# A change to a kernel

A Trainium2 kernel in raw Bass. Each change is traced through the code before it is run; then its result is given, and at the end why.

## The inputs

From the reference program:

~~~python
D_MODEL = 1024
BATCH = 1
SEQ = 256
DEPTH = 2
N_MIXERS = 4
D_FF = 2816
EPS = 1e-6
S5_GROUP = 16
S5_GROUPS = D_MODEL // S5_GROUP
S5_STATE = 64
DT_MIN = 1e-3
DT_MAX = 1e-1
CONV_W = 31
GM_CHUNK = 128
GM_E = 2 * D_MODEL
GM_HEADS = 8
HEAD_DIM = 64
AT_HEADS = D_MODEL // HEAD_DIM
PATTERNS = ((128, 1), (512, 4), (2048, 16))
N_PATTERNS = len(PATTERNS)
BLOCK = 128
NUM_BUCKETS = 32
MAX_DISTANCE = 2048
N_A_LAYERS = DEPTH // 2
N_B_LAYERS = DEPTH - N_A_LAYERS
ALPHA = (2.0 * DEPTH) ** 0.25
BETA = (8.0 * DEPTH) ** -0.25
LN_EPS = 1e-5
NEG_INF = -1e30
RET_HEADS = 4
RET_QK_DIM = D_MODEL // RET_HEADS
RET_V_DIM = 2 * D_MODEL // RET_HEADS
RET_CHUNK = 128
RET_IN = 2 * RET_HEADS * RET_QK_DIM + 2 * RET_HEADS * RET_V_DIM
NSA_HEADS = 16
NSA_GROUPS = 4
NSA_REP = NSA_HEADS // NSA_GROUPS
NSA_HEAD_DIM = D_MODEL // NSA_HEADS
N_BRANCH = 3
CMP_STRIDE = 16
CMP_LEN = 2 * CMP_STRIDE
CMP_HIDDEN = 256
SLC_BLOCK = 64
SLC_TOPK = 16
WINDOW = 512
Q_BLOCK = 128
PEER_HEADS = 8
def setup_inputs(seed=0):
    out = dict(first_inputs(seed))
    for name, value in second_inputs(seed + 1).items():
        if name != "x":
            out[name + "_2"] = value
    return out
def setup_inputs(seed=0):
    import zlib
    import numpy as np
    out = dict(_drawn_inputs(seed))
    spreads = {}
    factors = {'s5_a_re': 200.0,
     's5_b_glu': 8.0,
     'cv_b_in': 6.198,
     'cv_dw_b': 3.854,
     'cv_ln_b': 6.541,
     'cv_b_out': 4.499,
     'ada_b_2': 3.247,
     'kv_ada_b_2': 29.218,
     'cmp_pe_2': 8.0,
     'cmp_b1_2': 64.0,
     's5_a_im': 15.884,
     's5_log_dt': 15.933,
     's5_b_re': 23.762,
     's5_b_im': 24.406,
     's5_c_re': 23.658,
     's5_c_im': 24.693}
    for name, (base, spread) in spreads.items():
        noise = np.random.default_rng([zlib.crc32(name.encode()), seed]).standard_normal(out[name].shape)
        drawn = base * np.exp(spread * noise) if base else spread * noise
        out[name] = jnp.asarray(drawn.astype(out[name].dtype))
    for name, factor in factors.items():
        out[name] = (out[name] * factor).astype(out[name].dtype)
    return out
~~~

## The kernel

This version passes the check below. Parts that the changes do not touch are left out, as marked.

~~~python
from contextlib import ExitStack, contextmanager, nullcontext
import numpy as np
import concourse.bass as bass
from concourse import mybir
ALU = mybir.AluOpType
ACT = mybir.ActivationFunctionType
AX = mybir.AxisListType
F32 = mybir.dt.float32
F32R = mybir.dt.float32r
U32 = mybir.dt.uint32
I32 = mybir.dt.int32
P = 128
D = 1024
KC = D // P
# ... lines 15 to 17 left out
TILE = 1024
RING = 4
HALVES = 4
HALF = TILE // 2
# ... lines 22 to 26 left out
RH, RDK, RDV = 4, 256, 512
# ... lines 28 to 31 left out
PH, PK, PTOP = 8, 128, 16
ON_VECTOR, ON_GPSIMD, ON_SCALAR = (0, 1), (2,), (3,)
HELD = 40
EXTRA = 17
KEPT = HELD + EXTRA
# ... lines 37 to 43 stand in the diff
HELD_EXP = 28
STATE, GH = 64, 16
# ... lines 46 to 49 left out
MOD_ROWS = 16
# ... lines 51 to 66 left out
class Ring:
    def __init__(self, k, total):
        self.k, self.total = k, total
        self.landed = [k.nc.alloc_semaphore(f"landed{j}") for j in range(RING)]
        self.hi_done = k.nc.alloc_semaphore("hi_done")
        self.lo_done = k.nc.alloc_semaphore("lo_done")
        self.used = k.nc.alloc_semaphore("used")
# ... lines 74 to 76 left out
        first = self.next
        self.next += n
        return first
    def part(self, n, half, lo):
        return self.k.parts[:, (2 * n + half) % HALVES, lo, :]
    def raw(self, n, half):
        return self.k.ring[:, n % RING, half * HALF:(half + 1) * HALF]
    def wait_split(self, pe, n, half, i=0):
        pe.wait_ge(self.lo_done, 2 * n + half + 1 + 2 * RING * i)
    def wait_used(self, eng, n, more=0):
        eng.wait_ge(self.used, 2 * n + 2 + 2 * more)
    def split_hi(self, act, n, i=0, halves=(0, 1)):
        act.wait_ge(self.landed[n % RING], 16 * (n // RING + 1) + 16 * i)
        for half in halves:
            if not known(i) or n >= 2:
                act.wait_ge(self.used, 2 * n + half - HALVES + 1 + 2 * RING * i)
            act.activation(self.part(n, half, 0), self.raw(n, half), ACT.Copy).then_inc(self.hi_done, 1)
    def split_lo(self, v, n, i=0, halves=(0, 1)):
        for half in halves:
            v.wait_ge(self.hi_done, 2 * n + half + 1 + 2 * RING * i)
            v.tensor_tensor(self.part(n, half, 1), self.raw(n, half), self.part(n, half, 0).bitcast(F32),
                            ALU.subtract).then_inc(self.lo_done, 1)
    def lo_parts(self, eng, first, begin, end):
        if begin:
            eng.wait_ge(self.lo_done, 2 * (first + begin))
# ... lines 102 to 104 left out
    def stream(self, sp, early=(), late=()):
# ... lines 106 to 110 left out
        def load(n, i=0):
            if not known(i) or n >= RING:
                sp.wait_ge(self.lo_done, 2 * (n - RING) + 2 + 2 * RING * i)
            sp.dma_start(self.k.ring[:, n % RING, :], self.k.dram["wts"][n + i * RING]).then_inc(self.landed[n % RING], 16)
# ... lines 115 to 135 left out
def stage(k, names):
# ... lines 137 to 142 left out
        def _(pool):
            pool.drain()
    numbers = sorted(x.num for x in sems.values())
    begin = 0
    for at in range(1, len(numbers) + 1):
# ... lines 148 to 174 left out
        first = full * unroll
    else:
        first = unroll
# ... lines 178 to 180 left out
    at = COLS[name]
    return k.cols[:, at + i:at + i + 1] if known(i) else k.cols[:, bass.ds(i + at, 1)]
def bc(ap, shape):
    return ap.broadcast_to(shape)
# ... lines 185 to 187 left out
        def _(sp):
            k.w.stream(sp)
        @block.tensor
        def _(pe):
            for c2 in range(KC // 2):
                for c in (2 * c2, 2 * c2 + 1):
                    for tt in range(TT):
                        at = (c % 2) * T + tt * P
                        last = pe.transpose(k.ps[:, 4 + c2, at:at + P], src[:, tt, c * P:(c + 1) * P], k.ident[:, :])
                last.then_inc(s["turned"], 1)
        two = lambda ap: ap.rearrange("p (c t) -> p c t", c=2)
        @block.scalar
        def _(act):
            for c2 in range(KC // 2):
                act.wait_ge(s["turned"], c2 + 1)
                act.activation(k.hT[:, 0, 2 * c2:2 * c2 + 2, :], two(k.ps[:, 4 + c2, :]), ACT.Copy).then_inc(s["hi"], 1)
        @block.vector
        def _(v):
            for c2 in range(KC // 2):
                v.wait_ge(s["hi"], c2 + 1)
                v.tensor_tensor(k.hT[:, 1, 2 * c2:2 * c2 + 2, :], two(k.ps[:, 4 + c2, :]),
                                k.hT[:, 0, 2 * c2:2 * c2 + 2, :].bitcast(F32), ALU.subtract)
# ... lines 210 to 213 left out
        def _(sp):
            k.w.stream(sp)
        @block.scalar
        def _(act):
            for h in range(2):
                c = slice(h * n // 2, (h + 1) * n // 2)
                act.activation(dst[0][:, c], src[:, c], ACT.Copy).then_inc(s["hi"], 1)
        @block.vector
        def _(v):
            for h in range(2):
                c = slice(h * n // 2, (h + 1) * n // 2)
                v.wait_ge(s["hi"], h + 1)
                v.tensor_tensor(dst[1][:, c], src[:, c], dst[0][:, c].bitcast(F32), ALU.subtract)
def part(k, lo, n, m):
    return k.hT[:, lo, :, :].rearrange("p c t -> p (c t)")[:, 0:n * m].rearrange("p (c t) -> p c t", c=n)
def products(pe, out, a, b, start, stop):
    for x, y in ((0, 0), (0, 1), (1, 0)):
        last = pe.matmul(out, a(x), b(y), start=start and x + y == 0, stop=stop and x == 1)
    return last
class LastNorm:
    def __init__(self, k, gate, ln_g, ln_b, out):
        self.k, self.gate, self.ln_g, self.ln_b, self.out = k, gate, ln_g, ln_b, out
    def leave(self, s, block, last):
        k, gate, ln_g, ln_b, out = self.k, self.gate, self.ln_g, self.ln_b, self.out
        leaving = Leaving(k, s, last)
# ... lines 239 to 244 left out
        def _(sp):
            sp.dma_start(k.row[:, 0, :], k.dram["rows"][ROWS[ln_g]]).then_inc(s["g_in"], 16)
            sp.dma_start(k.row[:, 1, :], k.dram["rows"][ROWS[ln_b]]).then_inc(s["b_in"], 16)
            for n, (tt, cols) in enumerate(pieces):
                sp.wait_ge(s["l_normed"], n + 1)
                sp.dma_start(rows[:, tt, cols], k.x[:, tt, cols]).then_inc(s["out_done"], 16)
            sp.wait_ge(s["out_done"], 16 * len(pieces))
        @block.scalar
        def _(act):
            for tt in range(TT):
                act.wait_ge(s["l_moments"], tt + 1)
                act.activation(root(tt), aggr(tt)[:, 1:2], ACT.Sqrt, bias=k.eps[:, 2:3]).then_inc(s["l_rooted"], 1)
        @block.vector
        def _(v):
# ... lines 259 to 280 left out
            def finish(tt, cols):
                v.scalar_tensor_tensor(k.x[:, tt, cols], k.tmp[:, tt, cols], inverse(tt), k.row[:, 1, cols],
                                       ALU.mult, ALU.add).then_inc(s["l_normed"], 1)
# ... lines 284 to 298 left out
LEAVE_SEMS = (" rows_in l_biased l_squared l_bias l_gained l_rooted l_updated l_xsquared l_xbias l_xrooted l_normed"
              " l_moments l_inverse l_dve g_in b_in out_done")
class Leaving:
    def __init__(self, k, s, last):
        self.k, self.s, self.last = k, s, last
    def ready(self, eng, tt, half):
        if tt == 0:
            eng.wait_ge(self.s["rows_in"], half + 1)
        else:
            eng.wait_ge(self.k.w.used, 2 * self.last + half + 1)
    def warm(self, pe, n):
        k = self.k
        for j in range(n):
            pe.matmul(k.ps[:, 6, :], k.gatedT[:, 0, 0, 0:P], k.gatedT[:, 0, :, :].rearrange("p a n -> p (a n)"),
                      start=True, stop=True)
class PostNorm:
    def __init__(self, k, s, leaving, coef, biased=False):
        self.k, self.s, self.leaving, self.coef, self.biased = k, s, leaving, coef, biased
    def at(self, n):
        return self.k.stat[:, n:n + 1]
# ... lines 319 to 359 left out
class Entry:
# ... lines 361 to 365 left out
    def turned(self, kc):
        return self.k.ps[:, self.bank[kc], (kc % 2) * T:(kc % 2) * T + T]
    def leave(self, s, block, last):
        k = self.k
        self.left = True
        leaving = Leaving(k, s, last)
        norm = PostNorm(k, s, leaving, self.coef, self.bias)
        at = norm.at
# ... lines 374 to 379 stand in the diff
                           accum_out=at(10)).then_inc(s["l_xsquared"], 1)
            act.wait_ge(s["l_xsquared"], 1)
# ... lines 382 to 390 left out
        def _(v):
# ... lines 392 to 395 left out
            norm.gains(v, 1)
# ... lines 397 to 412 stand in the diff
        @block.scalar
        def _(act):
            for n in range(done, 2):
                k.w.split_hi(act, first + n)
            for kc in range(KC):
                act.wait_ge(s["e_turned"], self.banks(kc))
                act.activation(k.hT[:, 0, kc, :], self.turned(kc), ACT.Copy, scale=col(k, "norm_pre", pre * KC + kc)).then_inc(s["e_hi"], 1)
        @block.vector
        def _(v):
            st = Steps(v, s["e_dve"])
# ... lines 423 to 434 stand in the diff
                if self.of_bank(kc) == kc + 1:
                    last.then_inc(s["e_turned"], 1)
# ... lines 437 to 440 left out
    def enter(self, s, block, first, done):
# ... lines 442 to 451 left out
        turned = lambda kc: k.ps[:, bank[kc], (kc % 2) * T:(kc % 2) * T + T]
# ... lines 453 to 455 left out
        def _(act):
# ... lines 457 to 476 left out
            for kc in range(KC):
                act.wait_ge(s["e_turned"], banks(kc))
                act.activation(k.hT[:, 0, kc, :], turned(kc), ACT.Copy, scale=col(k, "norm_pre", pre * KC + kc)).then_inc(s["e_hi"], 1)
        @block.vector
        def _(v):
# ... lines 482 to 509 left out
            for tt in range(TT):
                v.wait_ge(s["e_rooted"], rooted + tt + 1)
                st.link(v.reciprocal(inv_x(tt), root_x(tt)))
                v.tensor_scalar(k.tmp[:, tt, :], k.x[:, tt, :], inv_x(tt), None, ALU.mult).then_inc(s["e_normed"], 1)
            for kc in range(KC):
                v.wait_ge(s["e_hi"], of_bank(kc))
                v.scalar_tensor_tensor(k.hT[:, 1, kc, :], turned(kc), col(k, "norm_pre", pre * KC + kc),
                                       k.hT[:, 0, kc, :].bitcast(F32), ALU.mult, ALU.subtract).then_inc(s["e_lo"], 1)
        @block.tensor
        def _(pe):
            warm(k, pe, first, WARM if post else 0)
            for tt in range(TT):
                pe.wait_ge(s["e_normed"], tt + 1)
                for kc in range(KC):
                    last = pe.transpose(turned(kc)[:, tt * P:(tt + 1) * P], k.tmp[:, tt, kc * P:(kc + 1) * P], k.ident[:, :])
                    if tt == TT - 1 and of_bank(kc) == kc + 1:
                        last.then_inc(s["e_turned"], 1)
def ln_row(k, n):
    return k.big[:, 28672 + 1024 * n:29696 + 1024 * n]
def ln_loads(k, gate, which=None):
    loads = [(ln_row(k, 0), bc(k.mod_rows[gate:gate + 1, :], [P, D]))]
    if which:
        loads += [(ln_row(k, 1), k.dram["rows"][ROWS["ln_g" + which]]), (ln_row(k, 2), k.dram["rows"][ROWS["ln_b" + which]])]
    return loads
class ModEntry:
    sems = "e_gained e_squared e_rooted e_updated e_inverse e_normed e_turned e_value e_odd e_hi e_lo e_dve e_rows"
# ... lines 536 to 542 stand in the diff
        norm = PostNorm(k, s, leaving, self.coef)
        half = norm.half
        root, inv, off = (lambda tt, at=at: k.stat[:, at + tt:at + tt + 1] for at in (4, 8, 10))
        aggr = lambda tt: k.stat[:, 12 + 2 * tt:14 + 2 * tt]
        stats = lambda tt: k.stat[:, 16 + 12 * tt:28 + 12 * tt]
        @block.scalar
# ... lines 549 to 554 stand in the diff
                act.wait_ge(s["l_moments"], tt + 1)
                act.activation(root(tt), aggr(tt)[:, 1:2], ACT.Sqrt, bias=k.eps[:, 2:3]).then_inc(s["l_rooted"], 1)
# ... lines 557 to 566 stand in the diff
                    norm.update(v, st, tt, WHOLE)
                return
            def gated(tt):
                for h in range(2):
                    leaving.ready(v, tt, h)
                    st.done(v.tensor_tensor(half(k.tmp[:, tt, :], h), k.ps[:, 2 * tt + h, :], half(ln_row(k, 0), h), ALU.mult))
            def moments(tt):
                st.wait()
                st.link(v.scalar_tensor_tensor(k.x[:, tt, :], k.x[:, tt, :], ALPHA, k.tmp[:, tt, :], ALU.mult, ALU.add))
# ... lines 576 to 588 left out
        def _(pe):
            leaving.warm(pe, LEAVE_WARM)
            if self.ln:
# ... lines 592 to 598 stand in the diff
    def value(self, kc):
        return self.k.tmp[:, kc // 4, (kc % 4) * T:(kc % 4) * T + T]
    def enter(self, s, block, first, done):
# ... lines 602 to 607 left out
        half = lambda ap, h: ap[:, h * HALF:(h + 1) * HALF]
        yg = lambda tt: k.big[:, 2048 + 1024 * tt:3072 + 1024 * tt]
        @block.scalar
        def _(act):
# ... lines 612 to 631 left out
            def high(kc):
# ... lines 633 to 636 left out
                act.activation(k.hT[:, 0, kc, :], self.value(kc), ACT.Copy).then_inc(s["e_hi"], 1)
# ... lines 638 to 645 left out
        def _(v):
            st = Steps(v, s["e_dve"])
            if self.left:
                if ln:
                    st.link(v.reciprocal(inv(1), root(1)))
# ... lines 651 to 656 stand in the diff
                        st.done(v.tensor_tensor(half(k.tmp[:, tt, :], h), k.ps[:, 2 * tt + h, :], half(ln_row(k, 0), h), ALU.mult))
                def moments(tt):
                    st.wait()
                    st.link(v.scalar_tensor_tensor(k.x[:, tt, :], k.x[:, tt, :], ALPHA, k.tmp[:, tt, :], ALU.mult, ALU.add))
# ... lines 661 to 675 left out
                v.tensor_scalar(k.x[:, 1, :], k.x[:, 1, :], aggr(1)[:, 0:1], inv(1), ALU.subtract, ALU.mult).then_inc(s["e_normed"], 1)
# ... lines 677 to 690 left out
            for kc in range(KC):
# ... lines 692 to 696 left out
                v.tensor_tensor(k.hT[:, 1, kc, :], self.value(kc), k.hT[:, 0, kc, :].bitcast(F32), ALU.subtract).then_inc(s["e_lo"], 1)
# ... lines 698 to 728 left out
class SplitEntry:
# ... lines 730 to 732 left out
    def enter(self, s, block, first, done):
        k, src, other = self.k, self.src, self.other
        @block.scalar
        def _(act):
# ... lines 737 to 743 left out
            for kc in range(KC):
# ... lines 745 to 748 left out
                act.activation(k.hT[:, 0, kc, :], src[:, kc, :], ACT.Copy).then_inc(s["e_hi"], 1)
# ... lines 750 to 752 left out
        def _(v):
# ... lines 754 to 760 left out
            for kc in range(KC):
# ... lines 762 to 764 left out
                v.tensor_tensor(k.hT[:, 1, kc, :], src[:, kc, :], k.hT[:, 0, kc, :].bitcast(F32), ALU.subtract).then_inc(s["e_lo"], 1)
def warm(k, pe, tile, n):
    hi = k.w.part(tile, 0, 0)
    for j in range(n):
        pe.matmul(k.ps[:, 6 + j % 2, :], hi[:, 0:P], hi, start=True, stop=True)
def splitting(k, block, first, n, after=None, act_first=None, entry=None, ahead=0, beside=None, leave=None):
# ... lines 771 to 810 left out
def column_quarter(k, pe, n, out, quarter):
    half = quarter // 2
    if quarter % 2 == 0:
        k.w.wait_split(pe, n, half)
    for kc in (2 * quarter, 2 * quarter + 1):
        q = kc % (KC // 2)
        last = products(pe, out, lambda lo: k.w.part(n, half, lo)[:, q * P:(q + 1) * P],
                        lambda lo: k.hT[:, lo, kc, :], start=kc == 0, stop=kc == KC - 1)
    if quarter % 2:
        last.then_inc(k.w.used, 1)
    return last
def column_product(k, pe, n, out, i=0, columns=None):
    for half in range(2):
# ... lines 824 to 830 left out
        last.then_inc(k.w.used, 1)
def paired_column_product(k, pe, n, out, i=0, columns=None):
    for half in range(2):
        k.w.wait_split(pe, n, half, i)
        for q in range(KC // 2):
            kc = half * (KC // 2) + q
            hi, lo = (k.w.part(n, half, p)[:, q * P:(q + 1) * P] for p in range(2))
# ... lines 838 to 845 left out
        last.then_inc(k.w.used, 1)
def row_product(k, pe, n, out, lhsT, start, stop, i=0):
    for half in range(2):
        k.w.wait_split(pe, n, half, i)
        for tt in range(TT):
            last = products(pe, out(tt, half), lambda lo: lhsT(lo, tt), lambda lo: k.w.part(n, half, lo), start, stop)
        last.then_inc(k.w.used, 1)
def last_row_products(k, pe, tiles, out, s):
    for tt in range(TT):
        for at, (n, lhsT, gated) in enumerate(tiles):
            if tt == 0 and gated:
                pe.wait_ge(*gated)
            for half in range(2):
                if tt == 0:
                    k.w.wait_split(pe, n, half)
                last = products(pe, out(tt, half), lambda lo: lhsT(lo, tt), lambda lo: k.w.part(n, half, lo), False,
                                at == len(tiles) - 1)
                if tt == TT - 1:
# ... lines 864 to 877 stand in the diff
        if entry:
            entry.enter(s, block, first, k.w.split_before(first))
        @block.sync
        def _(sp):
            k.w.stream(sp, early)
        @block.tensor
        def _(pe):
            def tile(f, j, i):
                if not known(f) or f >= 4:
                    pe.wait_ge(s["stored"], f - 3)
                column_product(k, pe, first + j, k.ps[:, 4 + j % 4, 0:T], i,
                               s["e_lo"] if entry and known(f) and f == 0 else None)
            rounds(pe, n, RING, tile)
        def after(act, f):
            k.w.wait_used(act, first + f)
            evacuate(act, f, k.ps[:, 4 + f % 4, 0:T]).then_inc(s["stored"], 1)
            if entry and entry.more and f < KC:
                entry.more_columns(act, s, f)
        def finished(v, f):
            if f >= 3:
                v.wait_ge(s["stored"], f - 2)
                finish(v, f - 3)
        beside = finished if finish else (lambda v, f: entry.rows(v, s, f)) if isinstance(entry, ModEntry) else None
        splitting(k, block, first, n, after, entry=entry, ahead=ahead, beside=beside)
def project_rows(k, groups=1, evacuate=None, start=True, stop=True, ahead=0, late=(), entry=None, beside=None, leave=None):
    n = KC * groups
    first = k.w.take(n)
    with stage(k, "stored beside " + (entry.sems if entry else "") + (LEAVE_SEMS if leave else "")) as (s, block):
# ... lines 906 to 908 left out
        def _(sp):
            k.w.stream(sp, (), late)
        @block.tensor
        def _(pe):
            for f in range(n - 2 if leave else n):
                g, kc = f // KC, f % KC
                if g >= 2 and kc == 0:
                    pe.wait_ge(s["stored"], 4 * (g - 1))
# ... lines 917 to 921 left out
            if leave:
                last_row_products(k, pe, [(first + f, lambda lo, tt, f=f: k.hT[:, lo, f, tt * P:(tt + 1) * P],
                                           (s["e_lo"], f + 1)) for f in (n - 2, n - 1)],
                                  lambda tt, half: k.ps[:, 2 * tt + half, :], s)
        def after(act, f):
            if f % KC == KC - 1:
                g = f // KC
                k.w.wait_used(act, first + f)
                for tt in range(TT):
                    for half in range(2):
                        evacuate(act, g, tt, half, k.ps[:, 4 * (g % 2) + 2 * tt + half, :]).then_inc(s["stored"], 1)
# ... lines 933 to 941 stand in the diff
    def __init__(self, k, first_row, rows, at):
# ... lines 943 to 946 left out
        at = MOD_AT + D * (m % MOD_BUFS)
# ... lines 948 to 963 left out
        kc, acc = m % KC, self.acc[m // KC]
# ... lines 965 to 984 left out
class ModSums:
# ... lines 986 to 989 left out
        self.first = self.rows[0][0]
# ... lines 991 to 1002 left out
        for kc in range(KC):
# ... lines 1004 to 1008 left out
        for half in range(2):
# ... lines 1010 to 1021 left out
    def stored(self, sp):
        sp.wait_ge(self.s["m_stored"], 16 * len(self.gates))
# ... lines 1024 to 1043 left out
        self.first = k.w.take(n)
    def tensor(self, pe, last=False):
# ... lines 1046 to 1064 left out
    first = k.w.take(items)
    @block.sync
    def _(sp):
        k.w.stream(sp)
    @block.tensor
    def _(pe):
        def item(f, j, i):
            if known(f) and f == 0:
                summed(pe)
            pe.wait_ge(s["held"], f + 1)
            row_product(k, pe, first + j, lambda tt, half: k.ps[:, 2 * tt + half, :],
                        lambda lo, tt: k.gatedT[:, j % 2, lo, tt * P:(tt + 1) * P], known(f) and f == 0, False, i)
        rounds(pe, items, RING, item)
    @block.scalar
    def _(act):
        def item(f, j, i):
            if known(f):
                gelus(act, f)
            k.w.split_hi(act, first + j, i)
        rounds(act, items, RING, item)
    @block.vector
    def _(v):
        def item(f, j, i):
            k.w.split_lo(v, first + j, i)
            if known(f):
                weights(v, f)
        lo_in_order(v)
        rounds(v, items, RING, item)
# ... lines 1093 to 1105 left out
def gated_mlp(k, items, ups, func, factor, early=(), start=True, beside=None, entry=None, ahead=0, late=(), paired=True, within=None, ready=None, leave=None):
# ... lines 1107 to 1112 left out
    n_tiles = per * items
    first = k.w.take(n_tiles)
# ... lines 1115 to 1120 left out
    with (nullcontext(within) if within else stage(k, " ".join(names))) as (s, block):
# ... lines 1122 to 1124 left out
        def _(sp):
            k.w.stream(sp, early, late)
# ... lines 1127 to 1252 left out
        def _(pool):
            def item(f, j, i):
# ... lines 1255 to 1259 left out
                pool.tensor_tensor(k.gatedT[:, j % 2, 0, :], k.acted[:, j % 2, :], bc(k.iota[:, 0:1], [P, T]),
                                   ALU.subtract).then_inc(s["gated_hi"], 1)
                pool.wait_ge(s["gated_hi"], f + 1)
                pool.tensor_tensor(k.gatedT[:, j % 2, 1, :], k.acted[:, j % 2, :], k.gatedT[:, j % 2, 0, :].bitcast(F32),
                                   ALU.subtract).then_inc(s["gated"], 1)
# ... lines 1265 to 1272 stand in the diff
    factor = (lambda f, j: k.other[:, j % 2, :]) if paired else (lambda f, j: k.ps[:, 4 + j % 4, T:2 * T])
    gated_mlp(k, FF // P, 2, ACT.Silu, factor, early, beside=beside, entry=entry, ahead=ahead,
              late=row_loads(k, f"post{i}{2 * j}") if ahead else (), paired=paired, leave=leave)
# ... lines 1276 to 1284 left out
        self.turned = [of_tiles(10240 + 4096 * n) for n in range(2)]
# ... lines 1286 to 1296 left out
        self.mult = picks[:, 512:768]
        self.work = [big[:, 0:512], big[:, 512:1024], acted]
        self.z = [big[:, 1024:1536], big[:, 1536:2048]]
class ScanTables:
# ... lines 1301 to 1303 left out
        self.k, self.par, self.at = k, s5_par(k), ScanLayout(k)
# ... lines 1305 to 1341 left out
    def place(self, act, s, b, part):
# ... lines 1343 to 1346 left out
        for dst, at, h in self.places[b]:
            ps = slice(64 * h, 64 * h + 64)
            act.activation(dst[part][ps, :, at:at + GH], self.sums[b % 2][part][ps], ACT.Copy).then_inc(s["placed"], 1)
# ... lines 1350 to 1356 left out
    def work(self, v, s):
        k, par, at = self.k, self.par, self.at
        st = Steps(v, s["table"])
        q = lambda n: par[:, n, :]
        tt = lambda o, a, b, op: st.link(v.tensor_tensor(q(o), q(a), q(b), op))
# ... lines 1362 to 1450 left out
        for n in range(6):
            m = 1 << n
            lo, hi = slice(0, m), slice(m, 2 * m)
# ... lines 1454 to 1479 left out
def s5(k, entry, leave):
    at = ScanLayout(k)
    into, turned, outof, inner, chunks = at.into, at.turned, at.outof, at.inner, at.chunks
    cols_of = lambda name, n: k.cols[:, COLS[name]:COLS[name] + n]
    first = k.w.take(KC)
    with stage(k, "stored g_turned g_act g_dve moved " + entry.sems) as (s, block):
# ... lines 1486 to 1488 left out
        def _(sp):
            k.w.stream(sp)
# ... lines 1491 to 1503 left out
        def put(n):
            part, g = batches[n]
# ... lines 1506 to 1509 left out
        splitting(k, block, first, KC, after, entry=entry)
        to = chunks.rearrange("p (c j) q -> p c j q", j=4)
# ... lines 1512 to 1514 left out
        def _(act):
            act.wait_ge(s["stored"], KC)
            for n in range(0, 16, 2):
                act.wait_ge(s["g_turned"], n + 1)
                act.activation(*put(n), ACT.Copy).then_inc(s["g_act"], 1)
                act.activation(*moves(KC - 2)[n], ACT.Copy)
        @block.vector
        def _(v):
            v.wait_ge(s["stored"], KC)
            for n in range(1, 16, 2):
                v.wait_ge(s["g_turned"], n + 1)
                v.tensor_copy(*put(n)).then_inc(s["g_dve"], 1)
                v.tensor_copy(*moves(KC - 2)[n])
        @block.gpsimd
        def _(pool):
            st = Steps(pool, s["moved"])
            for h in range(2):
                st.link(pool.tensor_tensor(at.skip[h].rearrange("p (s h) -> p s h", h=32), bc(cols_of("eye4", 32).unsqueeze(1), [P, 16, 32]),
                                   bc(cols_of("s5_d4", ST)[:, 16 * h:16 * h + 16].unsqueeze(2), [P, 16, 32]), ALU.mult))
            st.link(pool.memset(at.mult, 0.0))
            for c in range(0, KC - 2, 2):
                pool.wait_ge(s["stored"], c + 2)
                for move in moves(c):
                    st.link(pool.tensor_copy(*move))
# ... lines 1539 to 1541 left out
        def _(sp):
            k.w.stream(sp)
# ... lines 1544 to 1680 left out
    def gate(v, f):
# ... lines 1682 to 1684 left out
    project_rows(k, ahead=1, late=row_loads(k, "post01"), entry=SplitEntry(k, yT), leave=leave)
# ... lines 1686 to 1689 left out
def conv(k, mods, entry, leave):
# ... lines 1691 to 1708 left out
    n_tiles = 2 * KC
    first = k.w.take(n_tiles)
    done = k.w.split_before(first)
    names = "stored zero_v zero_p gated_v gated_p tap_v product tap_p diagonal tap_t chunk_v chunk_p chunk_t mean_in centred squared_ var_in rooted inverse normed "
    with stage(k, names + Entry.sems + " " + MOD_SEMS) as (s, block):
        entry.enter(s, block, first, done)
        mod = ModSums(k, mods, big[0:MOD_ROWS, 26624:27648], 6, (N_RET, N_PEER0, N_KV, N_NSA), s)
        k.w.split_to = first + n_tiles
        @block.sync
        def _(sp):
            k.w.stream(sp)
            mod.stored(sp)
# ... lines 1721 to 1726 left out
            pe.wait_ge(s["stored"], n_tiles)
# ... lines 1728 to 1751 left out
        def _(act):
            def store(f):
                c, gate = f // 2, f % 2
# ... lines 1755 to 1779 left out
            work, ahead = products_(), diagonals()
# ... lines 1781 to 1822 left out
        def _(v):
# ... lines 1824 to 1827 left out
            def taps():
                for m, c in enumerate(CONV_VECTOR):
                    acc = lambda p, m=m: sums_v[:, 2 * (m % 2) + p, :]
                    v.wait_ge(s["stored"], 2 * c + 2)
# ... lines 1832 to 1849 left out
            for c in range(KC):
                if c == 0:
                    v.wait_ge(s["mean_in"], 1)
                v.tensor_tensor(z[:, c, :], z[:, c, :], mean, ALU.subtract).then_inc(s["centred"], 1)
# ... lines 1854 to 1860 left out
        def _(pool):
# ... lines 1862 to 1865 left out
            def gated(c):
                pool.wait_ge(s["stored"], 2 * c + 2)
                pool.tensor_tensor(zp[:, c, PAD:L], a[:, c, :], g[:, c, :], ALU.mult).then_inc(s["gated_p"], 1)
            gated(CONV_GPSIMD[0])
            for m, c in enumerate(CONV_GPSIMD):
# ... lines 1871 to 1879 left out
                        gated(later[CONV_GATED.index(n)])
                pool.wait_ge(s["tap_p"], (m + 1) * (TAPS - 2))
# ... lines 1882 to 1888 stand in the diff
    qk = view(4096, 16, T)
    val = view(8192, TT, 2048)
    gate = view(12288, TT, 2048)
    dec = view(20480, RH, 384)
    rope = view(22016, 2, T)
    half = view(22528, 4, T)
    project_columns(k, 16, lambda act, f, ps: act.activation(raw[:, f, :], ps, ACT.Copy),
                    [(dec, k.dram["decay"]), (rope, k.dram["rope"])], entry=entry)
# ... lines 1897 to 1902 left out
    cos, sin = (bc(rope[:, n, :].unsqueeze(1), [P, 4, T]) for n in range(2))
    def rotate(v, sem, f):
# ... lines 1905 to 1908 left out
        x1, x2 = pairs(raw)[:, 0, heads], pairs(raw)[:, 1, heads]
        y1, y2 = pairs(qk)[:, 0, heads], pairs(qk)[:, 1, heads]
        out, a, b, op = ((y1, x1, cos, ALU.mult), (half, x2, sin, ALU.mult), (y1, y1, half, ALU.subtract),
                         (y2, x2, cos, ALU.mult), (half, x1, sin, ALU.mult), (y2, y2, half, ALU.add))[n % 6]
        if n:
# ... lines 1914 to 1921 stand in the diff
    prob = view(24576, RH, 384)
    n_tiles = 2 * KC
    first = k.w.take(n_tiles)
    done = k.w.split_before(first)
    k.w.split_to = first + n_tiles + 1
# ... lines 1927 to 1932 left out
    columns = lambda h, tt: out[:, tt, 512 * h:512 * h + 512]
# ... lines 1934 to 1940 stand in the diff
            k.w.stream(sp, (), ln_loads(k, 2, "00"))
            mod.stored(sp)
        @block.tensor
        def _(pe):
            def score(h):
                for c in range(2):
                    pe.matmul(k.ps[:, h, 0:T], qk[:, 8 + 2 * h + c, 0:P], qk[:, 2 * h + c, :], start=c == 0, stop=c == 1)
                for c in range(2):
                    last = pe.matmul(k.ps[:, h, T:T + P], qk[:, 8 + 2 * h + c, P:T], qk[:, 2 * h + c, P:T],
                                     start=c == 0, stop=c == 1)
                last.then_inc(s["scored"], 1)
            def attend(h):
                pe.wait_ge(s["decayed"], h + 1)
                if h >= 2:
                    pe.wait_ge(s["lo"], 4 * (h - 1))
# ... lines 1956 to 1966 left out
            def project(kc):
                pe.wait_ge(s["lo"], kc + 1)
# ... lines 1969 to 1990 left out
            turn(2)
# ... lines 1992 to 1999 stand in the diff
                act.wait_ge(s["moments"], h + 1)
# ... lines 2001 to 2006 left out
            def columns_hi(h):
                act.wait_ge(s["turned"], h + 1)
                for kc in range(4 * h, 4 * h + 4):
                    if kc >= KC:
                        k.w.wait_used(act, first + kc - KC)
                    act.activation(k.hT[:, 0, kc % KC, :], turned(kc), ACT.Copy).then_inc(s["hi"], 1)
            def weights(begin, end):
                for f in range(max(begin, done), end):
                    k.w.split_hi(act, first + f)
            weights(0, 2)
            scale(0)
            mod.scalar(act, lambda: columns_hi(0))
            scale(1)
            weights(2, 3)
            columns_hi(1)
            weights(3, 5)
            scale(2)
            weights(5, 7)
            columns_hi(2)
# ... lines 2026 to 2039 stand in the diff
            st = Steps(v, s["dve"])
            for h in range(RH):
                v.wait_ge(s["scored"], h + 1)
                v.tensor_tensor(prob[:, h, :], k.ps[:, h, 0:384], dec[:, h, :], ALU.mult).then_inc(s["decayed"], 1)
            def moments(h):
# ... lines 2045 to 2055 left out
                for tt in range(TT):
                    v.scalar_tensor_tensor(columns(h, tt), k.ps[:, bank(h, tt), :], aggr(h, tt)[:, 0:1],
                                           gate[:, tt, 512 * h:512 * h + 512], ALU.subtract, ALU.mult).then_inc(s["centred"], 1)
# ... lines 2059 to 2061 left out
            def columns_lo(h):
                for kc in range(4 * h, 4 * h + 4):
                    v.wait_ge(s["hi"], 2 * (kc // 2) + 2)
                    v.tensor_tensor(k.hT[:, 1, kc % KC, :], turned(kc), k.hT[:, 0, kc % KC, :].bitcast(F32),
                                    ALU.subtract).then_inc(s["lo"], 1)
# ... lines 2067 to 2069 left out
            columns_lo(1)
            moments(2)
# ... lines 2072 to 2077 stand in the diff
def peer(k, layer, entry, late, ahead, leave):
    big = k.big
# ... lines 2080 to 2098 left out
    W = big.rearrange("p (i t) -> p i t", i=PK)
# ... lines 2100 to 2104 left out
    iota = k.ps[:, 7, 0:P]
    with stage(k, PEER_SEMS) as (s, block):
        beside = HeldUps(k, HELD, func, W[:, PK - HELD:, :], 6, s)
        extra = k.w.take(EXTRA)
        @block.sync
        def _(sp):
            k.w.stream(sp)
        @block.gpsimd
        def _(pool):
            beside.lo_parts(pool, 0, HELD)
            k.w.split_lo(pool, extra)
        @block.tensor
        def _(pe):
            for tt in range(TT):
                for g in range(4):
                    if tt:
                        pe.wait_ge(s["stored"], g + 1)
# ... lines 2122 to 2133 left out
        def _(act):
            for n in range(8):
# ... lines 2136 to 2138 left out
                act.activation(sc_[:, n // 4, 4 * (n % 4):4 * (n % 4) + 4, :].rearrange("p c n -> p (c n)"),
                               k.ps[:, n % 4, :], ACT.Copy).then_inc(s["stored"], 1)
# ... lines 2141 to 2147 left out
        def _(v):
            st = Steps(v, s["dve"])
            def best16(rows, stored=None):
                for n, (r, vo, io) in enumerate(rows):
                    if stored is not None and n % 4 == 0:
                        v.wait_ge(s["stored"], stored + n // 4 + 1)
# ... lines 2154 to 2277 left out
        def _(pool):
            pool.wait_ge(s["picks_in"], 1)
            for g in range(groups):
                if g >= 2:
                    pool.wait_ge(s["scattered"], g - 1)
                second(pool, k.iota[:, :], g, on_gpsimd(g)).then_inc(s["second_p"], 1)
                if g % 4 in (1, 2) and g // 4 + 1 < EXTRA:
                    k.w.split_lo(pool, extra + g // 4 + 1, 0, (g % 4 - 1,))
# ... lines 2286 to 2368 left out
    project_columns(k, 16, keep, entry=entry, ahead=1)
    first = k.w.take(4)
    with stage(k, "blocked") as (s, block):
        @block.sync
        def _(sp):
            k.w.stream(sp)
        @block.tensor
        def _(pe):
            for kc in range(KC):
                n, half = first + kc // 2, kc % 2
                k.w.wait_split(pe, n, half)
                for tt in range(TT):
                    last = products(pe, k.ps[:, tt, :], lambda lo: k.hT[:, lo, kc, tt * P:(tt + 1) * P],
                                    lambda lo: k.w.part(n, half, lo), kc == 0, kc == KC - 1)
                last.then_inc(k.w.used, 1)
# ... lines 2384 to 2388 left out
        splitting(k, block, first, 4, after, ahead=1)
        @block.vector
        def _(v):
            for c in range(2):
                for m in range(16):
                    v.tensor_scalar(blk[:, c, m, :].rearrange("p (g n) -> p g n", g=NG),
                                    kvs[:, 4 * c:4 * c + 4, 2 * m:2 * m + CS * (NCMP - 1) + 1:CS],
                                    col(k, "cmp_pe", 16 * c + m), None, ALU.add).then_inc(s["blocked"], 1)
    first = k.w.take(8)
# ... lines 2398 to 2403 left out
        def _(sp):
            sp.dma_start(w2k, k.dram["cmp_w2k"]).then_inc(s["w2_in"], 16)
            sp.dma_start(w2v, k.dram["cmp_w2v"]).then_inc(s["w2_in"], 16)
            k.w.stream(sp)
# ... lines 2408 to 2475 left out
def nsa(k, leave):
# ... lines 2477 to 2495 left out
    first = k.w.take(1)
    gate = lambda qt: gates[:, qt, :].rearrange("p (h b) -> p b h", b=3)
# ... lines 2498 to 2507 left out
    with stage(k, names) as (s, block):
        @block.sync
        def _(sp):
            k.w.stream(sp)
# ... lines 2512 to 2667 left out
        def _(act):
# ... lines 2669 to 2676 left out
            for i in range(n_items + 5):
# ... lines 2678 to 2695 left out
                if j >= 0 and j % 2 == 0 and j + 1 < n_items:
# ... lines 2697 to 2701 left out
                    last.then_inc(s["stored"], 1)
            k.w.split_hi(act, first + 1)
    project_rows(k, ahead=1, late=ln_loads(k, 10, "10"), entry=SplitEntry(k, oT), leave=leave)
def build(nc, dram, out, total):
    with ExitStack() as ctx:
# ... lines 2707 to 2713 left out
        k.hT = sb("hT", [P, 2, KC, T], F32R)
        k.parts = sb("parts", [P, HALVES, 2, HALF], F32R)
        k.tmp = sb("tmp", [P, TT, D])
        k.big_t = sb("big", [P, PK * T])
        k.big = k.big_t[:, :]
        k.ident = sb("ident", [P, P])
        k.iota = sb("iota", [P, P])
# ... lines 2721 to 2731 left out
        k.ps = ctx.enter_context(nc.psum_tensor("ps", [P, 8, 512], F32))
# ... lines 2733 to 2736 left out
        k.val = k.big[:, 15360:16384].rearrange("p (c n) -> p c n", c=TT)
        k.kcT = k.big[:, 15104:15164]
        k.vc = k.big[:, 14848:15104]
        with stage(k, "in_ par_in") as (s, block):
            @block.scalar
            def _(act):
                par = s5_par(k)
                for n in (A_RE, A_IM, DT):
                    act.dma_start(par[:, n, :], dram["s5_par"][n]).then_inc(s["par_in"], 16)
                act.wait_ge(s["in_"], 64)
                act.activation(k.c_act[:, :], k.cols[:, COLS["c"]:COLS["c"] + KC], ACT.Silu)
                act.wait_ge(s["par_in"], 48)
            @block.vector
            def _(v):
                v.memset(k.select[:, 0:MOD_ROWS - 1], 0.0)
                v.memset(k.select[:, MOD_ROWS - 1:MOD_ROWS], 1.0)
                v.memset(k.select[:, MOD_ROWS:], 0.0)
                for m in (*ScanLayout(k).cx, ScanLayout(k).turned[0]):
                    v.memset(m, 0.0)
                v.memset(k.eps[:, 0:1], EPS)
                v.memset(k.eps[:, 1:2], 4 * EPS)
                v.memset(k.eps[:, 2:3], LN_EPS)
            @block.gpsimd
            def _(pool):
                pool.memset(ScanLayout(k).turned[1], 0.0)
                pool.memset(ScanLayout(k).outof[0][:, 0:ST // 2, :], 0.0)
            @block.sync
            def _(sp):
                sp.dma_start(k.x[:, :, :], k.dram["x_in"].rearrange("(a p) n -> p a n", p=P)).then_inc(s["in_"], 16)
                sp.dma_start(k.cols[:, :], k.dram["cols_in"]).then_inc(s["in_"], 16)
                sp.dma_start(k.ident[:, :], k.dram["ident_in"]).then_inc(s["in_"], 16)
                sp.dma_start(k.iota[:, :], k.dram["iota_in"]).then_inc(s["in_"], 16)
                k.w.stream(sp)
                sp.wait_ge(s["in_"], 64)
# ... lines 2771 to 2783 stand in the diff
        for step in steps:
            step()
# ... lines 2786 to 2796 left out
def lay_out(a):
# ... lines 2798 to 2869 left out
    dec = np.zeros((P, RH, 384))
# ... lines 2871 to 2899 left out
~~~

## The check

Each version is built for the chip and then run in the instruction-level simulator with its race detector on. The run must end, and the outputs must be finite and agree with the reference within bounds. A version can fail by a data race, a semaphore race, a deadlock, NaN or inf, wrong values, a read of memory that it has not written, or a refusal by the build. The simulator fills memory that was never written with NaN and refuses most reads of bytes that still belong to an earlier tile.

## Change 1, to the kernel above

~~~diff
--- before.py
+++ after.py
@@ -37,7 +37,7 @@
 PAIRS = ((0, 1, 16), (1, 2, 8), (3, 2, 4), (5, 3, 2), (8, 8, 1))
 N_PAIRS = sum(na * nb for _, na, nb in PAIRS)
 WARM, WARM_LN = 22, 24
-LEAVE_WARM = 18
+LEAVE_WARM = 20
 GATES = (2, 5, 10, 13)
 N_RET, N_PEER0, N_KV, N_NSA, N_PEER1 = range(5)
 NORMS = ((1, 0, None), (4, 3, 0), (7, 6, 1), (9, 8, 1), (12, 11, 2))
@@ -374,6 +374,7 @@
         @block.scalar
         def _(act):
             norm.squares(act, 0)
+            k.w.split_hi(act, last + 1)
             norm.squares(act, 1)
             act.wait_ge(s["l_updated"], 1)
             act.activation(k.ps[:, 4:6, :].rearrange("p b n -> p (b n)"), k.x[:, 0, :], ACT.Square, scale=1.0 / 32,
@@ -397,16 +398,12 @@
             norm.update(v, st, 1, IN_HALVES)
             v.wait_ge(s["l_xrooted"], 1)
             st.link(v.reciprocal(at(16), at(14)))
-            v.tensor_scalar(k.tmp[:, 0, :], k.x[:, 0, :], at(16), None, ALU.mult).then_inc(s["l_normed"], 1)
+            v.tensor_scalar(k.tmp[:, 0, :], k.x[:, 0, :], at(16), None, ALU.mult)
             v.wait_ge(s["l_xsquared"], 2)
             v.tensor_scalar(at(13), at(11), 1.0, EPS, ALU.mult, ALU.add).then_inc(s["l_xbias"], 1)
         @block.tensor
         def _(pe):
             leaving.warm(pe, LEAVE_WARM)
-            pe.wait_ge(s["l_normed"], 1)
-            for kc in range(KC):
-                pe.transpose(self.turned(kc)[:, 0:P], k.tmp[:, 0, kc * P:(kc + 1) * P], k.ident[:, :])
-            leaving.warm(pe, 2)
     def enter_left(self, s, block, first, done):
         k, pre = self.k, self.pre
         root, inv = k.stat[:, 15:16], k.stat[:, 17:18]
@@ -423,12 +420,15 @@
             st.link(v.reciprocal(inv, root))
             for cols in IN_HALVES:
                 v.tensor_scalar(k.tmp[:, 1, cols], k.x[:, 1, cols], inv, None, ALU.mult).then_inc(s["e_normed"], 1)
+            k.w.split_lo(v, first)
             for kc in range(KC):
                 v.wait_ge(s["e_hi"], self.of_bank(kc))
                 v.scalar_tensor_tensor(k.hT[:, 1, kc, :], self.turned(kc), col(k, "norm_pre", pre * KC + kc),
                                        k.hT[:, 0, kc, :].bitcast(F32), ALU.mult, ALU.subtract).then_inc(s["e_lo"], 1)
         @block.tensor
         def _(pe):
+            for kc in range(KC):
+                pe.transpose(self.turned(kc)[:, 0:P], k.tmp[:, 0, kc * P:(kc + 1) * P], k.ident[:, :])
             for kc in range(KC):
                 pe.wait_ge(s["e_normed"], 1 + kc // (KC // 2))
                 last = pe.transpose(self.turned(kc)[:, P:T], k.tmp[:, 1, kc * P:(kc + 1) * P], k.ident[:, :])
@@ -536,7 +536,7 @@
     def __init__(self, k, norm, ln=True, coef=1.0, more=None):
         self.k, self.norm, self.ln, self.coef, self.more = k, norm, ln, coef, more
         self.left = False
-    def leave(self, s, block, last):
+    def leave(self, s, block, last, stored=None):
         k = self.k
         self.left = True
         leaving = Leaving(k, s, last)
@@ -549,6 +549,7 @@
         def _(act):
             if not self.ln:
                 norm.squares(act, 0)
+                k.w.split_hi(act, last + 1)
                 norm.squares(act, 1)
                 return
             for tt in range(TT):
@@ -557,10 +558,13 @@
                 if tt == 0:
                     act.wait_ge(s["l_inverse"], 1)
                     act.activation(k.x[:, 0, :], k.x[:, 0, :], ACT.Identity, scale=inv(0), bias=off(0)).then_inc(s["l_normed"], 1)
+                    k.w.split_hi(act, last + 1)
         @block.vector
         def _(v):
             st = Steps(v, s["l_dve"])
             v.wait_ge(k.w.early, k.w.n_early)
+            if stored:
+                stored(v)
             if not self.ln:
                 for tt in range(TT):
                     norm.gains(v, tt)
@@ -592,7 +596,6 @@
                 pe.wait_ge(s["l_normed"], 1)
                 for kc in range(KC):
                     pe.transpose(self.turned(kc)[:, 0:P], k.x[:, 0, kc * P:(kc + 1) * P], k.ident[:, :])
-                leaving.warm(pe, 4)
     def turned(self, kc):
         at = kc // 2 % 2 * T
         return self.k.ps[:, kc // 4 + kc % 2 * 2, at:at + T]
@@ -651,6 +654,7 @@
                     for cols in IN_HALVES:
                         v.tensor_scalar(k.x[:, 1, cols], k.x[:, 1, cols], aggr(1)[:, 0:1], inv(1), ALU.subtract,
                                         ALU.mult).then_inc(s["e_normed"], 1)
+                k.w.split_lo(v, first)
             elif ln:
                 def gated(tt):
                     for h in range(2):
@@ -864,14 +868,6 @@
                     last.then_inc(k.w.used, 1)
                 elif at == len(tiles) - 1:
                     last.then_inc(s["rows_in"], 1)
-def split_ahead(k, pool, n):
-    pool.wait_ge(k.w.landed[n % RING], 16 * (n // RING + 1))
-    for half in range(2):
-        pool.wait_ge(k.w.used, 2 * n + half - HALVES + 1)
-        pool.tensor_tensor(k.w.part(n, half, 0), k.w.raw(n, half), bc(k.iota[:, 0:1], [P, HALF]),
-                           ALU.subtract).then_inc(k.w.hi_done, 1)
-    pool.wait_ge(k.w.lo_done, 2 * n)
-    k.w.split_lo(pool, n)
 def project_columns(k, n, evacuate, early=(), entry=None, ahead=0, finish=None):
     first = k.w.take(n)
     with stage(k, "stored " + (entry.sems if entry else "")) as (s, block):
@@ -933,9 +929,6 @@
         splitting(k, block, first, n, after if evacuate else None, ahead=ahead, entry=entry,
                   beside=beside and (lambda v, f: beside(v, s["beside"], f)), leave=leave)
         if leave:
-            @block.gpsimd
-            def _(pool):
-                split_ahead(k, pool, first + n)
             leave.leave(s, block, first + n - 1)
 class ModAccumulation:
     sems = "mod_bias mod_used mod_landed0 mod_landed1 mod_landed2 mod_landed3"
@@ -1265,8 +1258,6 @@
             if beside:
                 beside.gpsimd(pool, s)
             rounds(pool, items, BODY, item)
-            if ahead and leave:
-                split_ahead(k, pool, first + n_tiles)
         if leave:
             leave.leave(s, block, first + n_tiles - 1)
 def ffn(k, i, j, entry, leave, early=(), beside=None, ahead=1, paired=True):
@@ -1882,7 +1873,7 @@
                 pool.tensor_tensor(z[:, c, :], z[:, c, :], acc(1), ALU.add).then_inc(s["chunk_p"], 1)
             mod.gpsimd(pool)
     project_rows(k, ahead=1, late=row_loads(k, "post11", "cv_b_out"), entry=SplitEntry(k, sq), leave=leave)
-def retention(k, mods, entry):
+def retention(k, mods, entry, leave):
     big = k.big
     view = lambda at, c, n: big[:, at:at + c * n].rearrange("p (c t) -> p c t", c=c)
     raw = view(0, 16, T)
@@ -1914,8 +1905,8 @@
             v.wait_ge(sem, n)
         v.tensor_tensor(out, a, b, op).then_inc(sem, 1)
     project_rows(k, 4, store, ahead=1, beside=rotate)
-    retention_core(k, mods, qk, val, gate, dec)
-def retention_core(k, mods, qk, val, gate, dec):
+    retention_core(k, mods, qk, val, gate, dec, leave)
+def retention_core(k, mods, qk, val, gate, dec, leave):
     big = k.big
     view = lambda at, c, n: big[:, at:at + c * n].rearrange("p (c t) -> p c t", c=c)
     out = view(0, TT, 2048)
@@ -1934,7 +1925,7 @@
     def turned(kc):
         return k.ps[:, bank(kc // 4, kc % 4 // 2), kc % 2 * T:kc % 2 * T + T]
     names = "scored decayed summed moments rooted inverted centred scaled turned hi lo dve " + MOD_SEMS
-    with stage(k, names) as (s, block):
+    with stage(k, names + LEAVE_SEMS) as (s, block):
         mod = ModSums(k, mods, k.tmp[0:MOD_ROWS, 0, :], 0, (N_PEER1,), s)
         @block.sync
         def _(sp):
@@ -1992,8 +1983,11 @@
             project(6)
             project(7)
             turn(3)
-            for kc in range(KC, n_tiles):
+            for kc in range(KC, n_tiles - 2):
                 project(kc)
+            last_row_products(k, pe, [(first + kc, lambda lo, tt, kc=kc: k.hT[:, lo, kc % KC, tt * P:(tt + 1) * P],
+                                       (s["lo"], kc + 1)) for kc in (n_tiles - 2, n_tiles - 1)],
+                              lambda tt, half: k.ps[:, 2 * tt + half, :], s)
         @block.scalar
         def _(act):
             def scale(h):
@@ -2026,14 +2020,14 @@
             scale(3)
             weights(7, 9)
             columns_hi(3)
-            weights(9, n_tiles + 1)
+            weights(9, n_tiles)
             load_root_table(k, act)
         @block.gpsimd
         def _(pool):
             for f in range(done, 2):
                 k.w.split_lo(pool, first + f)
             mod.gpsimd(pool)
-            for f in range(2, n_tiles + 1):
+            for f in range(2, n_tiles):
                 k.w.split_lo(pool, first + f)
         @block.vector
         def _(v):
@@ -2072,6 +2066,7 @@
             moments(3)
             columns_lo(2)
             columns_lo(3)
+        leave.leave(s, block, first + n_tiles - 1, mod.stored)
 PEER_SEMS = ("scored stored dve maxed exped picked turned picks_in " + HELD_SEMS +
              " placed first second_v second_p second_a far scattered act_stored weighted extra_done extra_gelu extra_weighted"
              " held_hi held activated multiplied gated_hi gated low_out up_sum" + LEAVE_SEMS)
@@ -2771,13 +2766,14 @@
         mods = [ModAccumulation(k, *rows) for rows in (MOD_FFN01, MOD_FFN10, MOD_FFN11)]
         to_s5, to_ffn01, to_ffn10, to_conv = Entry(k, 1, True, 0.5), Entry(k, 2, True), Entry(k, 3, True, 0.5), Entry(k, 4, True, 0.5)
         to_ffn11, to_ret = Entry(k, 5, True, bias=True), ModEntry(k, N_RET, ln=False, coef=0.5)
+        to_peer0 = ModEntry(k, N_PEER0)
         to_kv, to_peer1 = ModEntry(k, N_KV, more=(N_NSA, other_columns(k))), ModEntry(k, N_PEER1)
         steps = [
             lambda: ffn(k, 0, 0, Entry(k, 0), to_s5, beside=ScanTables(k), paired=False), lambda: s5(k, to_s5, to_ffn01),
             lambda: ffn(k, 0, 1, to_ffn01, to_ffn10, beside=mods[0]),
             lambda: ffn(k, 1, 0, to_ffn10, to_conv, beside=mods[1]), lambda: conv(k, mods[:2], to_conv, to_ffn11),
-            lambda: ffn(k, 1, 1, to_ffn11, to_ret, beside=mods[2]), lambda: retention(k, mods[2:], to_ret),
-            lambda: peer(k, 0, ModEntry(k, N_PEER0), ln_loads(k, 5, "01"), 1, to_kv),
+            lambda: ffn(k, 1, 1, to_ffn11, to_ret, beside=mods[2]), lambda: retention(k, mods[2:], to_ret, to_peer0),
+            lambda: peer(k, 0, to_peer0, ln_loads(k, 5, "01"), 1, to_kv),
             lambda: (shared_kv(k, to_kv), nsa(k, to_peer1)),
             lambda: peer(k, 1, to_peer1, ln_loads(k, 13), 0, LastNorm(k, ln_row(k, 0), "ln_g11", "ln_b11", out)),
         ]
~~~

### Trace

1. Hunks in order.
- `LEAVE_WARM` 18 to 20: a count of matmuls into bank 6.
- `Entry.leave`: scalar gains `split_hi(act, last + 1)` (`parts`, `hi_done`). The vector write of `tmp[:, 0]` loses its `l_normed` increment. PE loses its wait, eight transposes and two warm matmuls.
- `enter_left`: vector gains `split_lo(v, first)` (`lo_done`); PE gains the eight transposes.
- `ModEntry.leave`: new argument `stored`, two `split_hi` calls, and four warm matmuls dropped.
- `ModEntry.enter`, left branch: `split_lo(v, first)`.
- `split_ahead` and its two calls go.
- Retention takes `leave`, gains `LEAVE_SEMS`, ends with `last_row_products`, and splits one tile fewer on both engines.
- `to_peer0` is created and passed to retention and peer.

2. `Entry.leave`, scalar. Can the new `split_hi` block the stage? With n = last+1, `act.wait_ge(self.used, 2 * n + half - HALVES + 1 ...)` asks for 2·last-1 and 2·last, the two halves of tile last-1. `last_row_products` increments `used` at `tt == TT - 1`, in the order last-1 half 0, half 1, last half 0, half 1. At that point PE waits for nothing more: the splits of last-1 and last were already waited on at tt = 0. `squares(act, 0)` before it belongs to tt = 0, served by `rows_in`. PE needs nothing from scalar's later work, so no cycle appears there. The slot written, (2n+half)%4, is that of tile last-1, and the `used` wait covers exactly its last reader. `hi_done` now has scalar as its sole writer in the printed path, with values 2n+1 and 2n+2 in order.

3. The lost `l_normed`. Who else waited on it in `Entry`? Only the removed PE wait is printed. The transposes now sit in the next stage and read `tmp[:, 0]` with no semaphore. The vector write precedes them by a whole stage, and the stage end is what must order them. The stage function is mostly omitted; its printed `pool.drain()` and the clearing of semaphore ranges fit a drained boundary. The first stage already leaves `v.memset(k.eps...)` without any increment for later stages to read. That is consistent with a boundary, though its lines are left out.

4. PSUM in `enter_left`. Could another engine be in the transpose banks when PE starts? Scalar first reads `turned(kc)` after `e_turned`, which is incremented only in the second PE loop, and vector reads after `e_hi`. For kc = 0 PE writes columns 0:P, then P:T of the same bank; both are PE writes in program order, and a transpose needs no accumulation there. At kc = 7 the last `of_bank` increment follows all 16 transposes. The counts of `e_turned` do not change.

5. Low parts. Formerly `split_ahead` gave `hi_done` and `lo_done` for first+n within the leaving stage. Now hi comes there and lo in the next one. For `first` = last+1, `split_lo` waits `hi_done` ≥ 2·first+1 and +2, both already reached. Does lo exist for every left entry? `Entry.enter_left` has it; in `ModEntry.enter` the call stands under `if self.left`, outside `if ln`, so `to_ret` with `ln=False` gets it too. `LastNorm.leave` does no split and peer 1 passes ahead 0, matching the old `if ahead and leave`.

6. Is `lo_done` still ordered across engines? The next tile's lo may be pool's. `lo_parts` contains `if begin: eng.wait_ge(self.lo_done, 2 * (first + begin))`, but its printed use, `beside.lo_parts(pool, 0, HELD)`, has begin 0 and makes no such wait. The calls in `splitting` are left out; where pool makes low parts in a later stage, the stage boundary likely orders them behind vector's.

7. Could the stream in a leaving stage need the postponed lo? `load(n)` waits `lo_done` ≥ 2(n-4)+2. Loads as far as last+4 need lo of tile last, made in the stage. A load of last+5 would need tile last+1 and hang. The bound of the stream is in omitted lines. `self.next` is last+1 after `take`, so a bound of RING tiles beyond it ends at last+4; nothing printed issues last+5.

8. Retention tail. n_tiles = 16. `project(8..13)` is followed by tiles 14 and 15 with waits `lo` ≥ 15 and ≥ 16, and hT slots 6 and 7. `weights(9, 16)` splits hi through 15; pool lo through 15. Tile 15 hi needs `used` 27 and 28, i.e. tile 13, which `project(13)` gives before the tail. Then `leave` splits tile 16, needing `used` relative 29 and 30: tile 14 at tt = 1. No cycle. The output is `k.ps[:, 2 * tt + half, :]`, which matches `gated` reading `k.ps[:, 2 * tt + h, :]`. Start is False, so the sums continue; whether `project` writes those same banks is in an omitted body, but the old `enter` read banks 2·tt+h after it.

9. Bank 6 warm matmuls in retention. `turned` readers could still be there. The tail has waited `lo` ≥ 16, so vector's last read is complete, and each lo waited on `hi`, so scalar's too. No conflict follows. `gatedT` was filled by the earlier MLP stages.

10. `tmp` and `stored`. Vector's `gated(0)` writes `tmp[:, 0]`, while ModSums uses `k.tmp[0:MOD_ROWS, 0, :]` as its staging rows. `stored(v)` waits `m_stored` ≥ 16·2, the full count the Trainium skill's DMA page requires, before that write. The sync engine waits on the same value; two waiters on one semaphore do not interfere. Pool's mod work comes before its lo splits and needs nothing from the leave.

11. Names and rows. `LEAVE_SEMS` starts with a space, so the concatenation splits properly, and its `l_` names do not meet retention's. `ln_loads(k, 2, "00")` already arrives as `late` there, and `v.wait_ge(k.w.early, k.w.n_early)` guards the gate row, as in `project_rows`. ModEntry's transposes reuse banks 0 to 3 after `l_normed`, which follows `l_inverse`; the lines placing `gated(1)` are left out. `split_to = first + n_tiles + 1` still yields done = 1 in peer.

12. Weighing. No printed line shows a certain fault. The riskiest new access is the unguarded read of `tmp[:, 0]` by the moved transposes, resting on the stage boundary (omitted lines, with the unsemaphored memsets as support). Next is the `lo_done` handover, which rests on the stage boundary too. For retention, `stored(v)` closes the `tmp` overwrite. The omitted stream bound is the remaining doubt. The forecast is that this version passes.

Verdict before the run: it passes the check (chance of passing: 74 in 100).

### Result

The version passed the check. It also gave the right result on a Trainium2 chip.

## Why change 1 passed

A near version failed with a data race:

~~~text
RaceCondition: Single-core race (core 0)
WRITE(tmp) without proper synchronization with prior op READ(tmp) that updates m_stored_14 to 16, but this WRITE only waited on m_stored_14 >= 0 since its last clear or decrement (4 increments before that are not counted). The prior op is SDMA packets on HWDGE queue of Activation (qActDynamicHW) engines 0 (#135 on engine 0).
Prior Instruction I-14264 : ACT DMACopy wait:S[m_out_14]>=2 out=[dt.float32@mod_rows_set+10240:[[1024, 1], [1, 1024]]] in=[dt.float32@tmp_set:[[2048, 1], [1, 1024]]] queue=qActDynamicHW mode=Copy oob_is_err=True cce_op=AluOpType.bypass single_packet=False ant_dge_precooked=True  update:S[m_stored_14]+=16
[cut]
~~~

From that version to this one:

~~~diff
--- before.py
+++ after.py
@@ -537,5 +537,5 @@
         self.k, self.norm, self.ln, self.coef, self.more = k, norm, ln, coef, more
         self.left = False
-    def leave(self, s, block, last):
+    def leave(self, s, block, last, stored=None):
         k = self.k
         self.left = True
@@ -564,4 +564,6 @@
             st = Steps(v, s["l_dve"])
             v.wait_ge(k.w.early, k.w.n_early)
+            if stored:
+                stored(v)
             if not self.ln:
                 for tt in range(TT):
@@ -2065,5 +2067,5 @@
             columns_lo(2)
             columns_lo(3)
-        leave.leave(s, block, first + n_tiles - 1)
+        leave.leave(s, block, first + n_tiles - 1, mod.stored)
 PEER_SEMS = ("scored stored dve maxed exped picked turned picks_in " + HELD_SEMS +
              " placed first second_v second_p second_a far scattered act_stored weighted extra_done extra_gelu extra_weighted"
~~~

The easiest place to break is `k.tmp` in the retention stage. `ModSums` there is given `k.tmp[0:MOD_ROWS, 0, :]`, and a DMA reads it on its way to `mod_rows`. The change brings `leave.leave(...)` into the same stage, so vector's `gated(0)` now writes `k.tmp[:, 0, :]` there. `leaving.ready` makes it wait on `rows_in`, which follows the matmuls and says nothing of that DMA.

In the kernel before the change, `gated` ran in `ModEntry.enter`, one stage later, behind `mod.stored(sp)` and the stage end. Now `mod.stored` is passed as `stored`, and `stored(v)` waits on `m_stored` before the first write.

The near version lacked exactly that argument and call. Its message names a WRITE(tmp) that waited only on `m_stored_14 >= 0`, against the read by I-14264, an Activation-queue DMA that updates the semaphore by 16. The writer's line is cut; it is likely the vector's `gated(0)`.

The deciding rule is on the DMA skill page: data of a DMA is ordered by its full completion count, so an engine reusing the source bytes is safe once it has waited for it or is ordered behind an engine that has. The message applies the same rule. The near version on the chip: not run; this version gave the right result there.

The trace in hindsight. The forecast was right. Step 10 decided it: it found the staging row in `k.tmp` and the `stored(v)` wait of 32 before vector's write. Step 12 ranked the moved transposes' read of `tmp[:, 0]` as riskier, and the `lo_done` handover next; the near failure lay in the `tmp` overwrite, which it named third and held to be closed by `stored(v)`.

Step 10 has one false clause: "Pool's mod work comes before its lo splits". The code has `for f in range(done, 2): k.w.split_lo(pool, first + f)` before `mod.gpsimd(pool)`, and only tiles 2 to 15 after it.

Steps 3, 6, 7 and 11 rested on left-out lines: stage boundary, `splitting`, stream bound, and `done` in peer. The pass settles these doubts for this build, along with the placing of `gated(1)`.

To carry over. When work from a later stage is pulled into an earlier one, check every buffer it writes for DMAs of the earlier stage that still read it, and for a wait on their full completion count, on the writing engine itself or on one that it is ordered behind.
